# A change to a kernel

A Trainium2 kernel in Tile. Each change is traced through the code before it is run; then its result is given, and at the end why.

## The inputs

From the reference program:

~~~python
D_MODEL = 2048
BATCH = 1
SEQ = 512
DEPTH = 1
CHUNK = 64
D_MIX = D_MODEL
D_A = D_MIX // 2
D_B = D_MIX - D_A
GROUP_DIM = 64
N_GROUPS_A = D_A // GROUP_DIM
N_GROUPS_B = D_B // GROUP_DIM
CONV_A_WIDTH = 3
CONV_B_WIDTH = 31
D_IN = 3 * D_A + 2 * D_B
D_FF = 4 * D_MODEL
EPS = 1e-6
kernel_name = "hybrid_shortconv_conformer_conv_block"
_drawn_inputs = setup_inputs
def setup_inputs(seed: int = 0) -> dict:
    key = jax.random.key(seed)
    ks = jax.random.split(key, 16)
    f32 = jnp.float32
    def normal(k, shape, scale):
        return jax.random.normal(k, shape, f32) * scale
    def gain(k, n):
        return jnp.ones((DEPTH, n), f32) + normal(k, (DEPTH, n), 0.02)
    return {
        "x": normal(ks[0], (BATCH, SEQ, D_MODEL), 1.0),
        "mix_pre_gain": gain(ks[1], D_MODEL),
        "w_in": normal(ks[2], (DEPTH, D_MODEL, D_IN), D_MODEL ** -0.5),
        "conv_a_w": normal(ks[3], (DEPTH, CONV_A_WIDTH, D_A), CONV_A_WIDTH ** -0.5),
        "conv_b_w": normal(ks[4], (DEPTH, CONV_B_WIDTH, D_B), CONV_B_WIDTH ** -0.5),
        "conv_b_bias": normal(ks[5], (DEPTH, D_B), 0.02),
        "ln_b_gain": gain(ks[6], D_B),
        "ln_b_bias": normal(ks[7], (DEPTH, D_B), 0.02),
        "w_out": normal(ks[8], (DEPTH, D_MIX, D_MODEL), D_MIX ** -0.5),
        "mix_post_gain": gain(ks[9], D_MODEL),
        "mlp_pre_gain": gain(ks[10], D_MODEL),
        "w_up": normal(ks[11], (DEPTH, D_MODEL, D_FF), D_MODEL ** -0.5),
        "w_down": normal(ks[12], (DEPTH, D_FF, D_MODEL), D_FF ** -0.5),
        "mlp_post_gain": gain(ks[13], D_MODEL),
    }
def setup_inputs(seed=0):
    import zlib
    import numpy as np
    out = dict(_drawn_inputs(seed))
    spreads = {}
    factors = {'conv_b_bias': 3.24,
     'ln_b_gain': 5.826,
     'ln_b_bias': 7.285,
     'mix_post_gain': 3.732,
     'mlp_pre_gain': 13.362,
     'mlp_post_gain': 17.156}
    for name, (base, spread) in spreads.items():
        noise = np.random.default_rng([zlib.crc32(name.encode()), seed]).standard_normal(out[name].shape)
        drawn = base * np.exp(spread * noise) if base else spread * noise
        out[name] = __import__('jax').numpy.asarray(drawn.astype(out[name].dtype))
    for name, factor in factors.items():
        out[name] = (out[name] * factor).astype(out[name].dtype)
    return out
~~~

## The kernel

This version passes the check below.

~~~python
from collections import deque
from contextlib import ExitStack
import concourse.bass as bass
import concourse.tile as tile
from concourse import mybir
from concourse._compat import with_exitstack
F32 = mybir.dt.float32
F32R = mybir.dt.float32r
AF = mybir.ActivationFunctionType
ALU = mybir.AluOpType
P = 128
S = 512
TOK = S // 2
D = 2048
DA = 1024
FF = 8192
EPS = 1e-6
KT = D // P
HALF = KT // 2
WCOLS = HALF * P
TAPS_A = 3
TAPS_B = 31
NB = DA // P
N_UP = FF // P
CHUNK = HALF
N_CHUNK = N_UP // CHUNK
START = 4
UP_PLAIN = 8
MT_B, MT_C, MT_V, MT_VAL, MT_GATE = (i * NB for i in range(5))
_PAR = {}
_at = 0
for _name, _n in (
    ("mix_pre_gain", KT),
    ("conv_a_w", TAPS_A * NB),
    ("conv_b_w", TAPS_B * NB),
    ("conv_b_bias", NB),
    ("ln_b_gain", NB),
    ("ln_b_bias", NB),
    ("mix_post_gain", KT),
    ("mlp_pre_gain", KT),
    ("mlp_post_gain", KT),
):
    _PAR[_name] = _at
    _at += _n
N_PAR = _at
@with_exitstack
def encoder_block(ctx: ExitStack, tc: tile.TileContext, x, par, w_in, w_out, w_up, w_down, out):
    nc = tc.nc
    pool = lambda name, bufs, **kw: ctx.enter_context(tc.tile_pool(name=name, bufs=bufs, **kw))
    const = pool("const", 1)
    stats = pool("stats", 2)
    tmp = pool("tmp", 9)
    raws = pool("raws", 6)
    slots = pool("slots", 42)
    psum = pool("psum", 7, space=bass.MemoryType.PSUM)
    psum_stat = pool("psum_stat", 1, space=bass.MemoryType.PSUM)
    dram = pool("dram", 1, space=bass.MemoryType.DRAM)
    ctx.enter_context(tc.manual_schedule())
    serial = iter(range(1 << 20))
    new = lambda p, shape, dt, tag: p.tile(shape, dt, name=f"{tag}_{next(serial)}", tag=tag)
    scratch = lambda cols=S: new(tmp, [P, cols], F32, "tmp")
    slot = lambda shape, dt=F32: new(slots, shape, dt, "slot")
    bank = lambda cols=S: new(psum, [P, cols], F32, "bank")
    par_sb = const.tile([P, N_PAR], F32, name="par_sb")
    nc.scalar.dma_start(par_sb, par)
    col = lambda name, i: par_sb[:, _PAR[name] + i : _PAR[name] + i + 1]
    ones = const.tile([P, P], F32, name="ones")
    nc.gpsimd.memset(ones, 1.0)
    eps = const.tile([P, 1], F32, name="eps")
    nc.gpsimd.memset(eps, EPS)
    def split(value, hi, lo, gain=None):
        if gain is None:
            nc.scalar.activation(hi, value, AF.Copy)
            nc.vector.tensor_tensor(lo, value, hi.bitcast(F32), op=ALU.subtract)
        else:
            nc.scalar.activation(hi, value, AF.Copy, scale=gain)
            nc.vector.scalar_tensor_tensor(
                out=lo, in0=value, scalar=gain, in1=hi.bitcast(F32), op0=ALU.mult, op1=ALU.subtract
            )
    def split_pair(value, gain=None):
        t = slot([P, 2, S], F32R)
        split(value, t[:, 0, :], t[:, 1, :], gain)
        return t
    class Stationary:
        AHEAD = 6
        def __init__(self):
            self.sources, self.raw, self.jobs, self.high, self.parts = [], [], [], [], []
            self.taken = 0
        def source(self, ap):
            self.sources.append(ap)
            return len(self.sources) - 1
        def load(self, upto):
            while len(self.raw) < min(upto, len(self.sources)):
                t = new(raws, [P, WCOLS], F32, "raw")
                nc.sync.dma_start(t, self.sources[len(self.raw)])
                self.raw.append(t)
        def get(self, n):
            self.load(n + 1)
            return self.raw[n]
        def plain(self, ap):
            n = self.source(ap)
            self.jobs.append((lambda: self.get(n), n + 1))
        def strassen(self, l11, l12, l21, l22):
            n11, n21, n22, n12 = (self.source(a) for a in (l11, l21, l22, l12))
            s = {}
            def add(name, a, b, op=ALU.subtract):
                s[name] = slot([P, WCOLS])
                nc.vector.tensor_tensor(s[name], a, b, op=op)
            def p1():
                return self.get(n11)
            def p6():
                add("s1", self.get(n21), self.get(n22), ALU.add)
                add("s2", s["s1"], self.get(n11))
                return s["s2"]
            def p5():
                return s["s1"]
            def p2():
                return self.get(n12)
            def p7():
                add("s3", self.get(n11), self.get(n21))
                return s["s3"]
            def p4():
                add("s4", self.get(n12), s["s2"])
                return self.get(n22)
            def p3():
                return s["s4"]
            first = n11
            self.jobs += [
                (p1, 0), (p6, 0), (p5, 0), (p2, 0), (p7, first + 2), (p4, first + 4), (p3, first + 4)
            ]
        def prepare(self, upto):
            upto = min(upto, len(self.jobs))
            while len(self.parts) < upto:
                while len(self.high) < min(len(self.parts) + 2, len(self.jobs)):
                    value = self.jobs[len(self.high)][0]()
                    hi = slot([P, WCOLS], F32R)
                    nc.scalar.activation(hi, value, AF.Copy)
                    self.high.append((value, hi))
                value, hi = self.high[len(self.parts)]
                lo = slot([P, WCOLS], F32R)
                nc.vector.tensor_tensor(lo, value, hi.bitcast(F32), op=ALU.subtract)
                done = self.jobs[len(self.parts)][1]
                if done:
                    self.load(done + self.AHEAD)
                self.parts.append((hi, lo))
        def take(self, n, ahead):
            first = self.taken
            self.taken += n
            self.prepare(self.taken + ahead)
            got = self.parts[first : first + n]
            self.parts[first : first + n] = [None] * n
            return got
    W = Stationary()
    halves = lambda w: [w[:, h * WCOLS : (h + 1) * WCOLS] for h in range(2)]
    def plain_tiles(w, order, group=0):
        for h in range(2):
            for m in order[:group]:
                W.plain(halves(w[m])[h])
        for m in order[group:]:
            for h in halves(w[m]):
                W.plain(h)
    short = deque((j, m + j) for j in range(NB) for m in (MT_C, MT_V, MT_B))
    in_plan = []
    for j in range(NB):
        in_plan += [("b", j, MT_GATE + j), ("b", j, MT_VAL + j)]
        if j > 0:
            in_plan += [("a", *short.popleft()) for _ in range(2)]
    in_plan += [("a", *s) for s in short]
    plain_tiles(w_in, [m for _, _, m in in_plan], START)
    plain_tiles(w_out, list(range(KT)), START)
    plain_tiles(w_up, list(range(UP_PLAIN)), START)
    for m in range(UP_PLAIN, N_UP, 2):
        W.strassen(*halves(w_up[m]), *halves(w_up[m + 1]))
    for c in range(N_CHUNK - 1):
        for m in range(KT):
            W.plain(w_down[c, m])
    for _ in range(2):
        for m in range(KT):
            W.plain(w_down[N_CHUNK - 1, m])
    def products(ps, blocks, first=True, last=True):
        todo = []
        for (shi, slo), (mhi, mlo) in blocks:
            todo += [(shi, mlo), (slo, mhi)]
        todo += [(shi, mhi) for (shi, _), (mhi, _) in blocks]
        for n, (s, m) in enumerate(todo):
            nc.tensor.matmul(ps, s, m, start=first and n == 0, stop=last and n == len(todo) - 1)
    def block(part, b):
        return tuple(w[:, b * P : (b + 1) * P] for w in part)
    def both(pair, cols=slice(0, S)):
        return pair[:, 0, cols], pair[:, 1, cols]
    def full_tile(parts, moving):
        ps = bank()
        products(ps, [(block(parts[k // HALF], k % HALF), both(moving[k])) for k in range(KT)])
        return ps
    def k_major(n, make_moving):
        pss = [bank() for _ in range(n)]
        for k in range(KT):
            h, b = divmod(k, HALF)
            if b == 0:
                parts = W.take(n, 0)
            mhi, mlo = both(make_moving(k))
            for ps, part in zip(pss, parts):
                hi, lo = block(part, b)
                nc.tensor.matmul(ps, hi, mlo, start=k == 0, stop=False)
                nc.tensor.matmul(ps, lo, mhi, start=False, stop=False)
                nc.tensor.matmul(ps, hi, mhi, start=False, stop=k == KT - 1)
        return pss
    def column_sums(tiles, cols=S):
        ps = new(psum_stat, [P, S], F32, "sums")
        for n, t in enumerate(tiles):
            nc.tensor.matmul(ps[:, :cols], ones, t, start=n == 0, stop=n == len(tiles) - 1)
        return ps[:, :cols]
    def inverse_root(ps, count, cols=S):
        y, v = scratch(cols), scratch(cols)
        nc.scalar.activation(y, ps, AF.Abs_reciprocal_sqrt, scale=1.0 / count, bias=eps)
        nc.vector.tensor_scalar(
            out=v, in0=ps, scalar1=1.0 / count, scalar2=EPS, op0=ALU.mult, op1=ALU.add
        )
        nc.vector.scalar_tensor_tensor(out=v, in0=v, scalar=-0.5, in1=y, op0=ALU.mult, op1=ALU.mult)
        nc.vector.tensor_tensor(v, v, y, op=ALU.mult)
        r = new(stats, [P, cols], F32, "rstd")
        nc.vector.scalar_tensor_tensor(out=r, in0=v, scalar=1.5, in1=y, op0=ALU.add, op1=ALU.mult)
        return r
    class Sum:
        def __init__(self, cols=S):
            self.total, self.cols = None, cols
        def add(self, t):
            if self.total is None:
                self.total = new(stats, [P, self.cols], F32, "sum")
                nc.gpsimd.tensor_copy(self.total, t)
            else:
                nc.gpsimd.tensor_tensor(self.total, self.total, t, op=ALU.add)
        def square(self, t):
            sq = scratch(self.cols)
            nc.scalar.activation(sq, t, AF.Square)
            return sq
        def add_square(self, t):
            self.add(self.square(t))
    background = deque()
    def pump(n):
        done = 0
        while background and done < n:
            alone, f = background[0]
            if alone and done:
                break
            background.popleft()
            f()
            done += 1
            if alone:
                break
    xs = {}
    def load_x(upto):
        for k in range(len(xs), min(upto, KT)):
            xs[k] = scratch()
            nc.sync.dma_start(xs[k], x[:, k * S : (k + 1) * S])
    x_sum = Sum()
    def mixer_input(k):
        load_x(k + 4)
        t = split_pair(xs[k], col("mix_pre_gain", k))
        x_sum.add_square(xs[k])
        u.append(t)
        return t
    load_x(1)
    W.load(2)
    load_x(2)
    u = []
    pss = k_major(START, mixer_input)
    half_par = const.tile([P, (TAPS_B + 2) * NB], F32, name="half_par")
    half = {}
    for name, at, n in (
        ("conv_b_w", 0, TAPS_B * NB), ("ln_b_gain", TAPS_B * NB, NB), ("ln_b_bias", (TAPS_B + 1) * NB, NB)
    ):
        nc.vector.tensor_scalar(
            out=half_par[:, at : at + n], in0=par_sb[:, _PAR[name] : _PAR[name] + n],
            scalar1=0.5, scalar2=None, op0=ALU.mult,
        )
        half[name] = at
    half_col = lambda name, i: half_par[:, half[name] + i : half[name] + i + 1]
    conv_b, conv_sum = [], Sum()
    norm = {}
    def glu(j, ps_gate, ps_val):
        g = slot([P, TAPS_B - 1 + S])
        nc.gpsimd.memset(g[:, : TAPS_B - 1], 0.0)
        t, v = scratch(), scratch()
        nc.vector.tensor_tensor(t, ps_gate, norm["x"], op=ALU.mult)
        nc.scalar.activation(t, t, AF.Tanh, scale=0.5)
        nc.vector.tensor_tensor(v, ps_val, norm["x"], op=ALU.mult)
        nc.vector.scalar_tensor_tensor(
            out=g[:, TAPS_B - 1 :], in0=t, scalar=1.0, in1=v, op0=ALU.add, op1=ALU.mult
        )
        if j % 2 == 0:
            norm["conv"] = slot([P, 2, S])
        acc = norm["conv"][:, j % 2, :]
        conv_b.append(acc)
        def tap(k):
            w = half_col("conv_b_w", k * NB + j)
            if k == 0:
                nc.vector.tensor_scalar(
                    out=acc, in0=g[:, :S], scalar1=w, scalar2=col("conv_b_bias", j),
                    op0=ALU.mult, op1=ALU.add,
                )
            else:
                nc.vector.scalar_tensor_tensor(
                    out=acc, in0=g[:, k : k + S], scalar=w, in1=acc, op0=ALU.mult, op1=ALU.add
                )
        for k in range(TAPS_B):
            background.append((False, lambda k=k: tap(k)))
        background.append((False, lambda: conv_sum.add(acc)))
    mixed = [None] * KT
    def short_conv(j, ps_c, ps_v, ps_b):
        r = norm["x"]
        c, v = scratch(), scratch()
        nc.vector.tensor_tensor(c, ps_c, r, op=ALU.mult)
        nc.vector.tensor_tensor(v, ps_v, r, op=ALU.mult)
        cv = slot([P, TAPS_A - 1 + S])
        nc.gpsimd.memset(cv[:, : TAPS_A - 1], 0.0)
        nc.vector.tensor_tensor(cv[:, TAPS_A - 1 :], c, v, op=ALU.mult)
        t = scratch()
        w = lambda k: col("conv_a_w", k * NB + j)
        nc.vector.tensor_scalar(out=t, in0=cv[:, :S], scalar1=w(0), scalar2=None, op0=ALU.mult)
        for k in range(1, TAPS_A):
            nc.vector.scalar_tensor_tensor(
                out=t, in0=cv[:, k : k + S], scalar=w(k), in1=t, op0=ALU.mult, op1=ALU.add
            )
        b = scratch()
        nc.vector.tensor_tensor(b, ps_b, r, op=ALU.mult)
        nc.vector.tensor_tensor(b, b, t, op=ALU.mult)
        mixed[j] = split_pair(b)
    ln_sum = Sum()
    def ln_mean():
        norm["mean"] = column_sums([conv_sum.total])
    def ln_center(j):
        t = conv_b[j]
        nc.vector.scalar_tensor_tensor(
            out=t, in0=norm["mean"], scalar=-1.0 / DA, in1=t, op0=ALU.mult, op1=ALU.add
        )
        ln_sum.add_square(t)
    def ln_var():
        norm["var"] = column_sums([ln_sum.total])
    def ln_root():
        norm["ln"] = inverse_root(norm["var"], DA)
    def ln_scale(j):
        t = conv_b[j]
        nc.vector.tensor_tensor(t, t, norm["ln"], op=ALU.mult)
        nc.scalar.activation(
            t, t, AF.Identity, scale=half_col("ln_b_gain", j), bias=half_col("ln_b_bias", j)
        )
        th = scratch()
        nc.scalar.activation(th, t, AF.Tanh)
        nc.vector.scalar_tensor_tensor(out=t, in0=th, scalar=1.0, in1=t, op0=ALU.add, op1=ALU.mult)
        mixed[NB + j] = split_pair(t)
    def layer_norm():
        background.append((True, ln_mean))
        for j in range(NB):
            background.append((False, lambda j=j: ln_center(j)))
        background.append((True, ln_var))
        background.append((False, ln_root))
        for j in range(NB):
            background.append((False, lambda j=j: ln_scale(j)))
    def x_norm():
        norm["x"] = inverse_root(column_sums([x_sum.total]), D)
    held = {"a": [], "b": []}
    evacuate = [x_norm] + [
        lambda j=j: glu(j, pss[2 * j], pss[2 * j + 1]) for j in range(START // 2)
    ]
    for n, (kind, j, m) in enumerate(in_plan[START:]):
        parts = W.take(2, 2)
        if n > 0:
            for f in evacuate:
                f()
            evacuate = []
        ps = full_tile(parts, u)
        if n == 0:
            for f in evacuate:
                f()
            evacuate = []
        held[kind].append(ps)
        if len(held[kind]) == (2 if kind == "b" else 3):
            evacuate.append(
                lambda f=glu if kind == "b" else short_conv, j=j, a=held[kind]: f(j, *a)
            )
            held[kind] = []
            if kind == "b" and j == NB - 1:
                evacuate.append(layer_norm)
        pump(9)
    last_short = evacuate
    o, o_sum = [None] * KT, Sum()
    def keep_output(m, ps):
        if m % 2 == 0:
            norm["o"] = slot([P, 2, S])
        o[m] = norm["o"][:, m % 2, :]
        nc.scalar.activation(o[m], ps, AF.Copy)
        sq = o_sum.square(ps)
        if m < KT - 1:
            o_sum.add(sq)
        return sq
    def mixed_input(k):
        if k == 0:
            for f in last_short:
                f()
        while mixed[k] is None:
            pump(1)
        if k < NB:
            pump(3)
        return mixed[k]
    pss = k_major(START, mixed_input)
    evacuate = [lambda m=m, ps=ps: keep_output(m, ps) for m, ps in enumerate(pss)]
    for m in range(START, KT):
        parts = W.take(2, 2)
        for f in evacuate:
            f()
        ps = full_tile(parts, mixed)
        evacuate = [lambda m=m, ps=ps: keep_output(m, ps)]
    last_sq = evacuate[0]()
    xr = []
    for k in range(0, KT, 2):
        t = slot([P, 2, S])
        nc.sync.dma_start(t, x[:, k * S : (k + 2) * S].rearrange("p (a b) -> p a b", a=2))
        xr.append(t)
    rstd_o = inverse_root(column_sums([o_sum.total, last_sq]), D)
    h_dram = dram.tile([P, KT * S], F32, name="h_dram")
    h_sum = Sum()
    lower, upper = slice(0, TOK), slice(TOK, S)
    mlp_in = []
    def mlp_input(k):
        h, t = xr[k // 2][:, k % 2, :], o[k]
        nc.vector.tensor_tensor(t, t, rstd_o, op=ALU.mult)
        nc.vector.scalar_tensor_tensor(
            out=h, in0=t, scalar=col("mix_post_gain", k), in1=h, op0=ALU.mult, op1=ALU.add
        )
        nc.scalar.activation(o[k], h, AF.Copy, scale=col("mlp_pre_gain", k))
        mlp_in.append(split_pair(o[k]))
        nc.scalar.dma_start(h_dram[:, k * S : (k + 1) * S], h)
        h_sum.add_square(h)
        return mlp_in[k]
    z_dram = dram.tile([P, N_UP * S], F32, name="z_dram")
    def relu_squared(m, value, out):
        nc.scalar.activation(out, value, AF.Relu)
        nc.scalar.activation(out, out, AF.Square)
        nc.scalar.dma_start(z_dram[:, m * S : (m + 1) * S], out)
    def h_norm():
        r = inverse_root(column_sums([h_sum.total]), D)
        nc.vector.tensor_tensor(r, r, r, op=ALU.mult)
        norm["h squared"] = r
    add = lambda out, a, b, op=ALU.add: nc.vector.tensor_tensor(out, a, b, op=op)
    t12, t3, t4 = [], [], []
    def right_sums(i):
        even, odd = o[2 * i], o[2 * i + 1]
        if i % 2 == 0:
            t3.append(slot([P, 4, TOK], F32R))
        if i % 4 == 0:
            t4.append(slot([P, 4, TOK]))
        s12, s3 = scratch(), scratch(TOK)
        add(s12[:, lower], even[:, upper], even[:, lower], ALU.subtract)
        add(s12[:, upper], odd[:, upper], s12[:, lower], ALU.subtract)
        add(s3, odd[:, upper], even[:, upper], ALU.subtract)
        add(t4[i // 4][:, i % 4, :], s12[:, upper], odd[:, lower], ALU.subtract)
        t12.append(split_pair(s12))
        split(s3, t3[i // 2][:, i % 2 * 2, :], t3[i // 2][:, i % 2 * 2 + 1, :])
    def last_right_sum(i):
        split(t4[i // 4][:, i % 4, :], *both(mlp_in[2 * i], upper))
    right_factor = {
        "r11": lambda i: both(mlp_in[2 * i], lower),
        "r21": lambda i: both(mlp_in[2 * i + 1], lower),
        "r22": lambda i: both(mlp_in[2 * i + 1], upper),
        "t1": lambda i: both(t12[i], lower),
        "t2": lambda i: both(t12[i], upper),
        "t3": lambda i: (t3[i // 2][:, i % 2 * 2, :], t3[i // 2][:, i % 2 * 2 + 1, :]),
        "t4": lambda i: both(mlp_in[2 * i], upper),
    }
    pending = deque()
    def run_pending():
        while pending:
            pending.popleft()()
    pss = k_major(START, mlp_input)
    late = [h_norm] + [lambda m=m, ps=ps: relu_squared(m, ps, scratch()) for m, ps in enumerate(pss)]
    for m in range(START, UP_PLAIN):
        parts = W.take(2, 2)
        run_pending()
        ps = full_tile(parts, mlp_in)
        pending.extend(late)
        late = []
        pending.append(lambda m=m, ps=ps: relu_squared(m, ps, scratch()))
        n = HALF // (UP_PLAIN - START)
        for i in range((m - START) * n, (m - START + 1) * n):
            right_sums(i)
    late_sums = deque(range(HALF))
    def product(name):
        (part,) = W.take(1, 3)
        run_pending()
        for _ in range(2):
            if late_sums:
                last_right_sum(late_sums.popleft())
        ps = bank(TOK)
        products(ps, [(block(part, i), right_factor[name](i)) for i in range(HALF)])
        return ps
    def evacuate(f, *args):
        pending.append(lambda: f(*args))
    for m in range(UP_PLAIN, N_UP, 2):
        c1, c2 = scratch(), scratch()
        p1, u = scratch(TOK), scratch(TOK)
        evacuate(nc.scalar.activation, p1, product("r11"), AF.Copy)
        evacuate(add, u, p1, product("t2"))
        p5 = product("t1")
        evacuate(add, c1[:, upper], u, p5)
        evacuate(add, c1[:, lower], p1, product("r21"))
        evacuate(add, u, u, product("t3"))
        evacuate(add, c2[:, upper], u, p5)
        evacuate(add, c2[:, lower], u, product("t4"), ALU.subtract)
        evacuate(relu_squared, m + 1, c2, c2)
        evacuate(add, c1[:, upper], c1[:, upper], product("r22"))
        evacuate(relu_squared, m, c1, c1)
    acc = []
    z, z_raw = {}, {}
    def load_z(k):
        z_raw[k] = scratch()
        nc.sync.dma_start(z_raw[k], z_dram[:, k * S : (k + 1) * S])
    def scale_z(k):
        add(z_raw[k], z_raw[k], norm["h squared"], ALU.mult)
    def split_z(k):
        z[k] = split_pair(z_raw.pop(k))
    def accumulate(c, m, ps, cols):
        if c == 0:
            if m % 2 == 0:
                norm["acc"] = slot([P, 2, S])
            acc.append(norm["acc"][:, m % 2, :])
            nc.scalar.activation(acc[m], ps, AF.Copy)
        else:
            add(acc[m][:, cols], acc[m][:, cols], ps)
    def down_tile(c, m, cols=slice(0, S)):
        (part,) = W.take(1, 3)
        run_pending()
        ps = bank(cols.stop - cols.start)
        products(ps, [(block(part, i), both(z[c * CHUNK + i], cols)) for i in range(CHUNK)])
        pending.append(lambda: accumulate(c, m, ps, cols))
    for k in range(2):
        load_z(k)
    for k in range(CHUNK):
        if k + 2 < CHUNK:
            load_z(k + 2)
        scale_z(k)
        split_z(k)
    for c in range(N_CHUNK - 1):
        for m in range(KT):
            down_tile(c, m)
            k = (c + 1) * CHUNK + m // 2
            if m % 2 == 0:
                load_z(k)
                if m > 0:
                    split_z(k - 1)
            else:
                scale_z(k)
        split_z((c + 2) * CHUNK - 1)
    h_back = {}
    def finish(cols, z_sum, last_sq):
        r = inverse_root(column_sums([z_sum.total, last_sq], TOK), D, TOK)
        for m in range(KT):
            def one(m=m):
                t, h = acc[m][:, cols], h_back[m]
                add(t, t, r, ALU.mult)
                nc.vector.scalar_tensor_tensor(
                    out=h[:, cols], in0=t, scalar=col("mlp_post_gain", m), in1=h[:, cols],
                    op0=ALU.mult, op1=ALU.add,
                )
                nc.sync.dma_start(out[:, m * S + cols.start : m * S + cols.stop], h[:, cols])
            yield one
    todo = deque()
    for n, cols in enumerate((lower, upper)):
        z_sum = Sum(TOK)
        for m in range(KT):
            down_tile(N_CHUNK - 1, m, cols)
            if n == 0:
                if m % 2 == 0:
                    pair = slot([P, 2, S])
                    nc.sync.dma_start(
                        pair, h_dram[:, m * S : (m + 2) * S].rearrange("p (a b) -> p a b", a=2)
                    )
                h_back[m] = pair[:, m % 2, :]
            if m < KT - 1:
                pending.append(lambda m=m, s=z_sum, cols=cols: s.add_square(acc[m][:, cols]))
            if todo and m > 0:
                pending.append(todo.popleft())
        run_pending()
        sq = z_sum.square(acc[KT - 1][:, cols])
        steps = finish(cols, z_sum, sq)
        todo.extend(steps)
        if n == 1:
            while todo:
                todo.popleft()()
def _blocks(w, k_order):
    k, m = w.shape
    w = w.reshape(k // P, P, m // P, P)[k_order]
    return w.transpose(2, 1, 0, 3).reshape(m // P, P, len(k_order) * P)
def _channels(v):
    return v.reshape(-1, P).T
def kernel(**inputs):
    import numpy as np
    import concourse.bacc as bacc
    from concourse.bass_utils import run_bass_kernel_spmd
    a = {k: np.asarray(v) for k, v in inputs.items()}
    natural = list(range(KT))
    even_odd = natural[0::2] + natural[1::2]
    w_up, w_down = a["w_up"][0], a["w_down"][0]
    arrays = {
        "x_in": a["x"][0].T.reshape(KT, P, S).transpose(1, 0, 2).reshape(P, KT * S),
        "par_in": np.concatenate([_channels(a[name][0]) for name in _PAR], axis=1),
        "w_in_in": _blocks(a["w_in"][0], natural),
        "w_out_in": _blocks(a["w_out"][0], natural),
        "w_up_in": np.concatenate(
            [
                _blocks(w_up[:, : UP_PLAIN * P], natural),
                _blocks(w_up[:, UP_PLAIN * P :], even_odd),
            ]
        ),
        "w_down_in": np.stack(
            [
                _blocks(w_down, list(range(c * CHUNK, (c + 1) * CHUNK)))
                for c in range(N_CHUNK)
            ]
        ),
    }
    arrays = {k: np.ascontiguousarray(v) for k, v in arrays.items()}
    nc = bacc.Bacc("TRN2", target_bir_lowering=False, num_devices=1, dynamic_dma_scratch_size=1024)
    args = [nc.dram_tensor(k, v.shape, F32, kind="ExternalInput").ap() for k, v in arrays.items()]
    args.append(nc.dram_tensor("h_out", (P, KT * S), F32, kind="ExternalOutput").ap())
    with tile.TileContext(nc) as tc:
        encoder_block(tc, *args)
    r = run_bass_kernel_spmd(nc, [arrays], core_ids=[0])
    got = r.results[0]["h_out"]
    return got.reshape(P, KT, S).transpose(2, 1, 0).reshape(1, S, D)
~~~

## The check

Each version is built for the chip and then run in the instruction-level simulator with its race detector on. The run must end, and the outputs must be finite and agree with the reference within bounds. A version can fail by a data race, a semaphore race, a deadlock, NaN or inf, wrong values, a read of memory that it has not written, or a refusal by the build. The simulator fills memory that was never written with NaN and refuses most reads of bytes that still belong to an earlier tile. Tile gives a tile its slot at its first write; tiles of one tag take their slots in the order in which the code first writes them, while other ready work may be reordered; a deadlock over slots is found when the kernel is built.

## Change 1, to the kernel above

~~~diff
--- before.py
+++ after.py
@@ -62,7 +62,7 @@
     slot = lambda shape, dt=F32: new(slots, shape, dt, "slot")
     bank = lambda cols=S: new(psum, [P, cols], F32, "bank")
     par_sb = const.tile([P, N_PAR], F32, name="par_sb")
-    nc.scalar.dma_start(par_sb, par)
+    nc.scalar.dma_start(par_sb[:, :KT], par[:, :KT])
     col = lambda name, i: par_sb[:, _PAR[name] + i : _PAR[name] + i + 1]
     ones = const.tile([P, P], F32, name="ones")
     nc.gpsimd.memset(ones, 1.0)
@@ -97,6 +97,22 @@
         def get(self, n):
             self.load(n + 1)
             return self.raw[n]
+        def pieces(self, count):
+            assert not self.raw and not self.parts
+            for n in range(count):
+                self.raw.append(new(raws, [P, WCOLS], F32, "raw"))
+                self.high.append(None)
+                self.parts.append((slot([P, WCOLS], F32R), slot([P, WCOLS], F32R)))
+            raw, parts = list(self.raw), list(self.parts)
+            def load(i):
+                c = slice(i * 2 * P, (i + 1) * 2 * P)
+                for n in range(count):
+                    nc.sync.dma_start(raw[n][:, c], self.sources[n][:, c])
+            def cut(i):
+                c = slice(i * 2 * P, (i + 1) * 2 * P)
+                for n in range(count):
+                    split(raw[n][:, c], *(t[:, c] for t in parts[n]))
+            return load, cut
         def plain(self, ap):
             n = self.source(ap)
             self.jobs.append((lambda: self.get(n), n + 1))
@@ -159,13 +175,8 @@
         for m in order[group:]:
             for h in halves(w[m]):
                 W.plain(h)
-    short = deque((j, m + j) for j in range(NB) for m in (MT_C, MT_V, MT_B))
-    in_plan = []
-    for j in range(NB):
-        in_plan += [("b", j, MT_GATE + j), ("b", j, MT_VAL + j)]
-        if j > 0:
-            in_plan += [("a", *short.popleft()) for _ in range(2)]
-    in_plan += [("a", *s) for s in short]
+    in_plan = [("b", j, m + j) for j in range(NB) for m in (MT_GATE, MT_VAL)]
+    in_plan += [("a", j, m + j) for j in range(NB) for m in (MT_C, MT_V, MT_B)]
     plain_tiles(w_in, [m for _, _, m in in_plan], START)
     plain_tiles(w_out, list(range(KT)), START)
     plain_tiles(w_up, list(range(UP_PLAIN)), START)
@@ -198,6 +209,8 @@
             h, b = divmod(k, HALF)
             if b == 0:
                 parts = W.take(n, 0)
+            if HALF // 2 <= b and b - HALF // 2 < n:
+                W.prepare(W.taken + b - HALF // 2 + 1)
             mhi, mlo = both(make_moving(k))
             for ps, part in zip(pss, parts):
                 hi, lo = block(part, b)
@@ -236,35 +249,46 @@
             return sq
         def add_square(self, t):
             self.add(self.square(t))
-    background = deque()
+    chains = [deque() for _ in range(3)]
+    norm_steps = deque()
     def pump(n):
-        done = 0
-        while background and done < n:
-            alone, f = background[0]
-            if alone and done:
-                break
-            background.popleft()
-            f()
-            done += 1
-            if alone:
-                break
+        while n > 0:
+            ready = [c for c in chains if c]
+            for c in ready:
+                c.popleft()()
+            n -= len(ready)
+            if not any(chains[:2]) and norm_steps and not norm_steps[0][0]:
+                norm_steps.popleft()[1]()
+                n -= 3
+            elif not ready:
+                return
+    def pump_sums():
+        if not any(chains[:2]) and norm_steps and norm_steps[0][0]:
+            norm_steps.popleft()[1]()
     xs = {}
     def load_x(upto):
         for k in range(len(xs), min(upto, KT)):
             xs[k] = scratch()
             nc.sync.dma_start(xs[k], x[:, k * S : (k + 1) * S])
     x_sum = Sum()
+    load_pieces, cut_pieces = W.pieces(START)
     def mixer_input(k):
-        load_x(k + 4)
+        if k % 2 == 0 and k < HALF:
+            cut_pieces(k // 2)
+        load_x(k + 6)
         t = split_pair(xs[k], col("mix_pre_gain", k))
         x_sum.add_square(xs[k])
         u.append(t)
         return t
-    load_x(1)
-    W.load(2)
-    load_x(2)
+    for i in range(HALF // 2):
+        load_x(min(2 * i + 1, 5))
+        load_pieces(i)
+        load_x(min(2 * i + 2, 5))
+    nc.scalar.dma_start(par_sb[:, KT:], par[:, KT:])
+    W.load(START + 2)
     u = []
     pss = k_major(START, mixer_input)
+    x_sums = column_sums([x_sum.total])
     half_par = const.tile([P, (TAPS_B + 2) * NB], F32, name="half_par")
     half = {}
     for name, at, n in (
@@ -303,29 +327,32 @@
                 nc.vector.scalar_tensor_tensor(
                     out=acc, in0=g[:, k : k + S], scalar=w, in1=acc, op0=ALU.mult, op1=ALU.add
                 )
-        for k in range(TAPS_B):
-            background.append((False, lambda k=k: tap(k)))
-        background.append((False, lambda: conv_sum.add(acc)))
+        chains[j % 2].extend((lambda k=k: tap(k)) for k in range(TAPS_B))
+        chains[j % 2].append(lambda: conv_sum.add(acc))
     mixed = [None] * KT
     def short_conv(j, ps_c, ps_v, ps_b):
         r = norm["x"]
-        c, v = scratch(), scratch()
-        nc.vector.tensor_tensor(c, ps_c, r, op=ALU.mult)
-        nc.vector.tensor_tensor(v, ps_v, r, op=ALU.mult)
+        c, v, b, t = (scratch() for _ in range(4))
         cv = slot([P, TAPS_A - 1 + S])
         nc.gpsimd.memset(cv[:, : TAPS_A - 1], 0.0)
-        nc.vector.tensor_tensor(cv[:, TAPS_A - 1 :], c, v, op=ALU.mult)
-        t = scratch()
-        w = lambda k: col("conv_a_w", k * NB + j)
-        nc.vector.tensor_scalar(out=t, in0=cv[:, :S], scalar1=w(0), scalar2=None, op0=ALU.mult)
-        for k in range(1, TAPS_A):
-            nc.vector.scalar_tensor_tensor(
-                out=t, in0=cv[:, k : k + S], scalar=w(k), in1=t, op0=ALU.mult, op1=ALU.add
-            )
-        b = scratch()
-        nc.vector.tensor_tensor(b, ps_b, r, op=ALU.mult)
-        nc.vector.tensor_tensor(b, b, t, op=ALU.mult)
-        mixed[j] = split_pair(b)
+        for to, ps in ((c, ps_c), (v, ps_v), (b, ps_b)):
+            nc.vector.tensor_tensor(to, ps, r, op=ALU.mult)
+        def tap(k):
+            w = col("conv_a_w", k * NB + j)
+            if k == 0:
+                nc.vector.tensor_scalar(
+                    out=t, in0=cv[:, :S], scalar1=w, scalar2=None, op0=ALU.mult
+                )
+            else:
+                nc.vector.scalar_tensor_tensor(
+                    out=t, in0=cv[:, k : k + S], scalar=w, in1=t, op0=ALU.mult, op1=ALU.add
+                )
+        def finish():
+            mixed[j] = split_pair(b)
+        chains[2].append(lambda: nc.vector.tensor_tensor(cv[:, TAPS_A - 1 :], c, v, op=ALU.mult))
+        chains[2].extend((lambda k=k: tap(k)) for k in range(TAPS_A))
+        chains[2].append(lambda: nc.vector.tensor_tensor(b, b, t, op=ALU.mult))
+        chains[2].append(finish)
     ln_sum = Sum()
     def ln_mean():
         norm["mean"] = column_sums([conv_sum.total])
@@ -350,30 +377,24 @@
         nc.vector.scalar_tensor_tensor(out=t, in0=th, scalar=1.0, in1=t, op0=ALU.add, op1=ALU.mult)
         mixed[NB + j] = split_pair(t)
     def layer_norm():
-        background.append((True, ln_mean))
-        for j in range(NB):
-            background.append((False, lambda j=j: ln_center(j)))
-        background.append((True, ln_var))
-        background.append((False, ln_root))
-        for j in range(NB):
-            background.append((False, lambda j=j: ln_scale(j)))
+        norm_steps.append((True, ln_mean))
+        norm_steps.extend((False, lambda j=j: ln_center(j)) for j in range(NB))
+        norm_steps.append((True, ln_var))
+        norm_steps.append((False, ln_root))
+        norm_steps.extend((False, lambda j=j: ln_scale(j)) for j in range(NB))
     def x_norm():
-        norm["x"] = inverse_root(column_sums([x_sum.total]), D)
+        norm["x"] = inverse_root(x_sums, D)
     held = {"a": [], "b": []}
     evacuate = [x_norm] + [
         lambda j=j: glu(j, pss[2 * j], pss[2 * j + 1]) for j in range(START // 2)
     ]
-    for n, (kind, j, m) in enumerate(in_plan[START:]):
+    for kind, j, m in in_plan[START:]:
         parts = W.take(2, 2)
-        if n > 0:
-            for f in evacuate:
-                f()
-            evacuate = []
+        for f in evacuate:
+            f()
+        evacuate = []
+        pump_sums()
         ps = full_tile(parts, u)
-        if n == 0:
-            for f in evacuate:
-                f()
-            evacuate = []
         held[kind].append(ps)
         if len(held[kind]) == (2 if kind == "b" else 3):
             evacuate.append(
@@ -382,7 +403,7 @@
             held[kind] = []
             if kind == "b" and j == NB - 1:
                 evacuate.append(layer_norm)
-        pump(9)
+        pump(10)
     last_short = evacuate
     o, o_sum = [None] * KT, Sum()
     def keep_output(m, ps):
@@ -400,8 +421,6 @@
                 f()
         while mixed[k] is None:
             pump(1)
-        if k < NB:
-            pump(3)
         return mixed[k]
     pss = k_major(START, mixed_input)
     evacuate = [lambda m=m, ps=ps: keep_output(m, ps) for m, ps in enumerate(pss)]
~~~

### Trace

1. Hunks in order.
 - `par_sb` is loaded in two DMAs, columns `:KT` first and `KT:` later.
 - `pieces(4)` creates 4 `raw` tiles and 8 `slot` tiles, with quarter-wise `load` and `cut`.
 - `in_plan` becomes 16 "b" entries, then 24 "a" entries.
 - `k_major` gains `W.prepare(...)` at b = 4..7.
 - `background` becomes three `chains` plus `norm_steps`, with `pump` and `pump_sums`.
 - `load_x` reaches k+6 (tag `tmp`, 9 slots).
 - `x_sums` is formed early in the single `psum_stat` bank.
 - `glu`, `short_conv` and `layer_norm` queue onto the new structures.
 - The first in-plan trip evacuates before `full_tile`. `pump(9)` becomes `pump(10)`, and `pump(3)` disappears.

2. Parameters. Before the second DMA only `col("mix_pre_gain", k)` could be needed, at columns 0..15, and the first DMA writes them. `nc.scalar.dma_start(par_sb[:, KT:], ...)` precedes `half_par` and every other `col` in the code. All bytes have a writer before their first read.

3. Stationary bookkeeping. `plain_tiles` queues the first halves of four w_in tiles as jobs 0..3, with sources 0..3. `pieces(4)` appends 4 entries to each of `raw`, `high` and `parts`, so indices stay aligned. `take(4, 0)` at k=0 asks for `prepare(4)` and does nothing. Cut i covers columns 256i..256i+255, which are blocks 2i and 2i+1, and runs at k = 2i inside `make_moving`, before that trip's matmuls. The values are right.

4. `tmp`. At trip k, `load_x(k + 6)` leaves xs[k]..xs[k+5] live, 6 tiles, plus squares: at most 8 or so of 9. `short_conv` holds c, v, b, t, and a concurrent `glu` or layer-norm step adds two. This fits.

5. Do the chains finish? Chains 0 and 1 each get 4 x 32 = 128 steps. Trip 0 runs 5 rounds. Chain 0 receives work at trips 0, 2, 6, 10 and chain 1 at 0, 4, 8, 12, so neither runs dry early. Trips 0..14 give 75 rounds. From trip 15 each short conv adds 6 steps, giving 13 rounds per 3 trips: 127 rounds by trip 26, and 128 in trip 27. `pump_sums` runs `ln_mean` at trip 28. Centers take 4 + 4 at trips 28 and 29, `ln_var` runs at 30, root and scales through 32. The last trip is 35, so `while mixed[k] is None: pump(1)` never meets a lone `True` step. Only short conv 7 remains for it, and chain 2 supplies that. No endless Python loop.

6. `psum_stat` has one bank. `x_sums` is read in `x_norm` at trip 0. `ln_mean` is read by centers that all precede `ln_var`. Tile orders the reuse. For `bank`, the final a-entry holds 3 and the next `k_major` takes 4, so 7 of 7. These fit.

7. `slot` count (42).
 - At trip 12: u 16, weights 9, conv pairs 4, g tiles 6 = 35.
 - Around trips 32..34: u 16, weights 9, layer-norm and short results up to 15, one `cv` = 41.
 - In the MLP `k_major` at k=15: `o` 8, last `xr` 1, `mlp_in` 16, weights 8 + 8 + 1 = 42. Exactly enough.

8. `raw` tag (6 slots) during the first `k_major`. Before it, `W.load(START + 2)` fills raws 0..5. At k=4, b=4, `W.prepare(5)` runs before `make_moving(4)`. It makes hi of jobs 4 and 5 and lo of job 4, then `done` = 5 and `self.load(done + self.AHEAD)` = load(11). That emits DMAs for raws 6..10. Raw 6 needs raw 0's slot. Is raw 0 finished? No: `cut_pieces(2)` comes later in this same trip and `cut_pieces(3)` at k=6, both reading `raw[n][:, c]`. Four new raw tiles, 6 to 9, are therefore asked for before the last reads of raws 0 to 3.

9. Does anything before `cut_pieces(3)` need raw 6? At k=5, `W.prepare(6)` extends `high` to 7 entries: job 6 calls `get(6)` and `nc.scalar.activation(hi, value, AF.Copy)` reads raw 6. This ScalarE instruction stands before the ScalarE copies of `cut_pieces(3)`. In code order the cycle is: hi(6) waits for raw 6's DMA, raw 6 waits for raw 0's release, the release waits for the cut at k=6, and that cut is behind hi(6) on ScalarE, whose queue the Trainium skill's TensorE page calls strict FIFO. On the sync queue raw 6 also stands ahead of xs[9].

10. Could reordering open the cycle? `cut_pieces(3)` writes part tiles already holding slots and reads loaded raws, so it is ready on its own. A scheduler free to lift it over hi(6) would escape. However, the kernel enters `tc.manual_schedule()`, and its hand interleaving (`pump`, `pending`, the former placing of evacuations after the first `full_tile`) is written for a kept order. The definition of that mode is left out, so this is the deciding uncertainty.

11. Do the later `k_major` calls repeat this? There every raw is consumed by its own hi and lo before `load(n + 7)` reuses it, so raw n+6 follows the last read of raw n. Only the pieces break that rule.

12. Weighing. Arithmetic, banks, `slot` and `tmp` close. The remaining fault is the raw-slot cycle of steps 8 and 9, certain if instructions keep code order and avoided if the cuts may overtake. The forecast is a deadlock over `raw` slots found at build, with a pass as the serious alternative.

Verdict before the run: it deadlocks (chance of passing: 42 in 100).

### Result

The version deadlocked.

~~~text
DeadlockException: Deadlock detected!
Tile raw_40_238 (needed by I-239, InstDMACopy from kernel.py::95) is waiting for a slot of tag 'raw' of pool 'raws' (bufs=6); all of that tag's slots are held by raw_0_86, raw_18_127, raw_39_236, raw_3_89, raw_6_92, raw_9_95.
If the tiles on a line above must be live at the same time, raise bufs= for their tag or give some of them another tag.
  line 645, in kernel: with tile.TileContext(nc) as tc:
~~~

## Trying a fix

Step 8 found it: raw_39 and raw_40 are its raws 6 and 7. In the message raw_39 already has raw 4's slot, so raw_40 is the first to stick: raws 0 to 3 (raw_0, raw_3, raw_6, raw_9) await cuts, and raw_18 its lo. Prefetch must wait for the last cut.

~~~diff
--- before.py
+++ after.py
@@ -87,4 +87,5 @@
             self.sources, self.raw, self.jobs, self.high, self.parts = [], [], [], [], []
             self.taken = 0
+            self.uncut = 0
         def source(self, ap):
             self.sources.append(ap)
@@ -100,4 +101,5 @@
         def pieces(self, count):
             assert not self.raw and not self.parts
+            self.uncut = HALF // 2
             for n in range(count):
                 self.raw.append(new(raws, [P, WCOLS], F32, "raw"))
@@ -113,4 +115,5 @@
                 for n in range(count):
                     split(raw[n][:, c], *(t[:, c] for t in parts[n]))
+                self.uncut -= 1
             return load, cut
         def plain(self, ap):
@@ -157,5 +160,5 @@
                 nc.vector.tensor_tensor(lo, value, hi.bitcast(F32), op=ALU.subtract)
                 done = self.jobs[len(self.parts)][1]
-                if done:
+                if done and not self.uncut:
                     self.load(done + self.AHEAD)
                 self.parts.append((hi, lo))
~~~

At k=5 and k=6, raws 6 and 7 are loaded through get, into the slots that lo of jobs 4 and 5 freed. The last cut runs at k=6. At k=7 load(14) leaves exactly raws 8 to 13 live, six of six. The main remaining risk is the slot tag, recounted as 42 of 42 at k=15 of the MLP pass, or another fault so far hidden behind this one. Chance of passing: 85 in 100.

The patched version passed the check.

The run confirms that gating `load` on `uncut` clears the deadlock and that no second fault was hidden; the patched version was not run on a chip. It does not test each count alone. It cures the fault, giving up the deeper prefetch at k=4 to 6. "Prefetch must wait for the last cut" is too strong: sources 6 and 7 load before it. Running `prepare` after the cuts, from k=6, would be another place for the fix; it was not run.

## Why change 1 failed

The rule is that a load may ask for a tile only when a slot of its tag is free, or is freed by reads that do not wait for that load or for work kept behind it. Before the change, source n + 6 was asked for only after the last read of source n in the code. That the build does not move the cuts ahead is inferred from the message, since `manual_schedule` is not printed.

On a chip. The build stops while the instructions are being ordered, so no program exists and nothing reaches a chip.

The trace in hindsight. The forecast was right, though the cycle drawn was not the one met. Step 8 decided it: `load(11)` is issued before the last reads of the piece tiles.

Step 8 is false in "Raw 6 needs raw 0's slot": source 6 took the slot of source 4, and source 7 waits. Its "Four new raw tiles, 6 to 9" is also short by one: `load(11)` asks for five, 6 to 10, before those last reads.

Step 9 is false in "raw 6 waits for raw 0's release", so its ScalarE loop through hi(6) is not the reported one.

Step 10 rested on the unprinted `manual_schedule`. The result settles its doubt: the cuts did not overtake. The patched version keeps the early `prepare` and holds back only the load-ahead until the pieces are cut.

To carry over. When a change keeps tiles of a prefetched tag live longer or prepares later work early, count, at each load, the tiles whose last read stands later in the code, add the tile asked for, and check that the total does not exceed the tag's `bufs`.
